# The GpSimd engine's share of the last post-norm residual update in a two-layer encoder step

A Trainium2 kernel in raw Bass, reviewed for correctness before it was run.

## The reference

~~~python
import math
import jax, jax.numpy as jnp
from jax import lax
import numpy as np
D_MODEL = 1024
BATCH = 1
SEQ = 1024
DEPTH = 2
DEC_BATCH = 1
DEC_SEQ = 64
PAST_LEN = 256
CHUNK = 64
Q_BLOCK = 128
N_EVEN = (DEPTH + 1) // 2
N_ODD = DEPTH // 2
HEAD_DIM = 64
H_A = 4
DK_A = HEAD_DIM
DV_A = 2 * HEAD_DIM
H_B = 8
DK_B = HEAD_DIM
H_C = D_MODEL // HEAD_DIM
C_PAST_CHUNKS = 8
C_BAND_PAST = C_PAST_CHUNKS * CHUNK
REL_CLIP = 256
D_FF = 4 * D_MODEL
NORM_EPS = 1e-6
A_QK = H_A * 2 * DK_A
A_V = H_A * DV_A
B_QK = H_B * DK_B
D_IN_EVEN = 2 * A_QK + A_V + 3 * B_QK + H_B
D_MIX = A_V + B_QK
NEG_INF = -1e30
kernel_name = 'hybrid_streaming_encoder_step'
def rmsnorm(x, g):
    xf = x.astype(jnp.float32)
    y = xf * lax.rsqrt(jnp.mean(xf * xf, axis=-1, keepdims=True) + NORM_EPS)
    return (y * g.astype(jnp.float32)).astype(x.dtype)
def alibi_slopes():
    return 2.0 ** (-8.0 * jnp.arange(1, H_A + 1, dtype=jnp.float32) / H_A)
def diff_attention(q, k, v, q_pos, k_pos, lam):
    s = jnp.einsum('bqhmd,bkhmd->bmhqk', q, k).astype(jnp.float32) * (DK_A ** -0.5)
    dist = jnp.abs(q_pos[:, None] - k_pos[None, :]).astype(jnp.float32)
    bias = -alibi_slopes()[:, None, None] * dist
    visible = (k_pos[None, :] // CHUNK) <= (q_pos[:, None] // CHUNK)
    p = jax.nn.softmax(jnp.where(visible, s + bias, NEG_INF), axis=-1)
    w = p[:, 0] - lam * p[:, 1]
    return jnp.einsum('bhqk,bkhd->bqhd', w.astype(v.dtype), v)
def forgetting_attention(q, k, v, cum_q, cum_k, q_pos, k_pos):
    s = jnp.einsum('bqhd,bkhd->bhqk', q, k).astype(jnp.float32) * (DK_B ** -0.5)
    decay = jnp.swapaxes(cum_q, 1, 2)[..., :, None] - jnp.swapaxes(cum_k, 1, 2)[..., None, :]
    visible = k_pos[None, :] <= q_pos[:, None]
    p = jax.nn.softmax(jnp.where(visible, s + decay, NEG_INF), axis=-1)
    return jnp.einsum('bhqk,bkhd->bqhd', p.astype(v.dtype), v)
def chunk_band_attention(q, k, v, q_pos, k_pos, table):
    s = jnp.einsum('bqhd,bkhd->bhqk', q, k).astype(jnp.float32) * (HEAD_DIM ** -0.5)
    rel = jnp.clip(q_pos[:, None] - k_pos[None, :], -REL_CLIP, REL_CLIP) + REL_CLIP
    bias = table.astype(jnp.float32)[:, rel]
    qc = q_pos[:, None] // CHUNK
    kc = k_pos[None, :] // CHUNK
    visible = (k_pos[None, :] >= 0) & (kc <= qc) & (kc >= qc - C_PAST_CHUNKS)
    p = jax.nn.softmax(jnp.where(visible, s + bias, NEG_INF), axis=-1)
    return jnp.einsum('bhqk,bkhd->bqhd', p.astype(v.dtype), v)
def diff_lambda(lq1, lk1, lq2, lk2, lam_init):
    f = jnp.float32
    return (jnp.exp(jnp.sum(lq1.astype(f) * lk1.astype(f)))
            - jnp.exp(jnp.sum(lq2.astype(f) * lk2.astype(f))) + lam_init)
def even_project(h, w_in, b_f):
    B, T, _ = h.shape
    z = h @ w_in
    cuts = np.cumsum([A_QK, A_QK, A_V, B_QK, B_QK, B_QK]).tolist()
    qa, ka, va, qb, kb, vb, fz = jnp.split(z, cuts, axis=-1)
    qa = qa.reshape(B, T, H_A, 2, DK_A)
    ka = ka.reshape(B, T, H_A, 2 * DK_A)
    va = va.reshape(B, T, H_A, DV_A)
    qb = qb.reshape(B, T, H_B, DK_B)
    kb = kb.reshape(B, T, H_B, DK_B)
    vb = vb.reshape(B, T, H_B, DK_B)
    logf = jax.nn.log_sigmoid(fz.astype(jnp.float32) + b_f.astype(jnp.float32))
    return qa, ka, va, qb, kb, vb, logf
def even_merge(oa, ob, subln_g, lam_init, w_out):
    B, T = oa.shape[:2]
    oa = rmsnorm(oa, subln_g) * (1.0 - lam_init)
    o = jnp.concatenate([oa.reshape(B, T, A_V), ob.reshape(B, T, B_QK)], axis=-1)
    return o @ w_out
def even_mixer_prompt(h, w_in, b_f, lam, subln_g, lam_init, w_out):
    B, T, _ = h.shape
    qa, ka, va, qb, kb, vb, logf = even_project(h, w_in, b_f)
    cum = jnp.cumsum(logf, axis=1)
    pos = jnp.arange(T, dtype=jnp.int32)
    ka5 = ka.reshape(B, T, H_A, 2, DK_A)
    def block(i):
        start = i * Q_BLOCK
        q_pos = start + jnp.arange(Q_BLOCK, dtype=jnp.int32)
        oa = diff_attention(lax.dynamic_slice_in_dim(qa, start, Q_BLOCK, axis=1), ka5, va, q_pos, pos, lam)
        ob = forgetting_attention(lax.dynamic_slice_in_dim(qb, start, Q_BLOCK, axis=1), kb, vb,
                                  lax.dynamic_slice_in_dim(cum, start, Q_BLOCK, axis=1), cum, q_pos, pos)
        return oa, ob
    oa, ob = lax.map(block, jnp.arange(T // Q_BLOCK, dtype=jnp.int32))
    oa = jnp.moveaxis(oa, 0, 1).reshape(B, T, H_A, DV_A)
    ob = jnp.moveaxis(ob, 0, 1).reshape(B, T, H_B, DK_B)
    return even_merge(oa, ob, subln_g, lam_init, w_out), (ka, va, kb, vb, logf)
def even_mixer_sample(h, c_ka, c_va, c_kb, c_vb, c_logf, w_in, b_f, lam, subln_g, lam_init, w_out):
    B, T, _ = h.shape
    P = c_ka.shape[1]
    qa, ka, va, qb, kb, vb, logf = even_project(h, w_in, b_f)
    ka_all = jnp.concatenate([c_ka, ka], axis=1).reshape(B, P + T, H_A, 2, DK_A)
    va_all = jnp.concatenate([c_va, va], axis=1)
    kb_all = jnp.concatenate([c_kb, kb], axis=1)
    vb_all = jnp.concatenate([c_vb, vb], axis=1)
    cum = jnp.cumsum(jnp.concatenate([c_logf.astype(jnp.float32), logf], axis=1), axis=1)
    q_pos = P + jnp.arange(T, dtype=jnp.int32)
    k_pos = jnp.arange(P + T, dtype=jnp.int32)
    oa = diff_attention(qa, ka_all, va_all, q_pos, k_pos, lam)
    ob = forgetting_attention(qb, kb_all, vb_all, cum[:, P:], cum, q_pos, k_pos)
    return even_merge(oa, ob, subln_g, lam_init, w_out), (ka, va, kb, vb, logf)
def odd_project(h, w_in):
    B, T, _ = h.shape
    q, k, v = jnp.split(h @ w_in, 3, axis=-1)
    return (q.reshape(B, T, H_C, HEAD_DIM), k.reshape(B, T, H_C, HEAD_DIM), v.reshape(B, T, H_C, HEAD_DIM))
def odd_mixer_prompt(h, w_in, table, w_out):
    B, T, _ = h.shape
    q, k, v = odd_project(h, w_in)
    pad = ((0, 0), (C_BAND_PAST, 0), (0, 0), (0, 0))
    kp = jnp.pad(k, pad)
    vp = jnp.pad(v, pad)
    band = C_BAND_PAST + CHUNK
    def chunk_fn(c):
        start = c * CHUNK
        q_pos = start + jnp.arange(CHUNK, dtype=jnp.int32)
        k_pos = start - C_BAND_PAST + jnp.arange(band, dtype=jnp.int32)
        return chunk_band_attention(lax.dynamic_slice_in_dim(q, start, CHUNK, axis=1),
                                    lax.dynamic_slice_in_dim(kp, start, band, axis=1),
                                    lax.dynamic_slice_in_dim(vp, start, band, axis=1),
                                    q_pos, k_pos, table)
    o = lax.map(chunk_fn, jnp.arange(T // CHUNK, dtype=jnp.int32))
    o = jnp.moveaxis(o, 0, 1).reshape(B, T, D_MODEL)
    W = min(C_BAND_PAST, T)
    return o @ w_out, (k[:, T - W:], v[:, T - W:])
def odd_mixer_sample(h, c_k, c_v, past_len, w_in, table, w_out):
    B, T, _ = h.shape
    W = c_k.shape[1]
    q, k, v = odd_project(h, w_in)
    k_all = jnp.concatenate([c_k, k], axis=1)
    v_all = jnp.concatenate([c_v, v], axis=1)
    q_pos = past_len + jnp.arange(T, dtype=jnp.int32)
    k_pos = past_len - W + jnp.arange(W + T, dtype=jnp.int32)
    o = chunk_band_attention(q, k_all, v_all, q_pos, k_pos, table).reshape(B, T, D_MODEL)
    return o @ w_out, (k_all[:, T:], v_all[:, T:])
def squared_relu_mlp(h, w_up, w_down):
    u = jax.nn.relu(h @ w_up)
    return (u * u) @ w_down
def setup_inputs(seed: int = 0) -> dict:
    key = jax.random.key(seed)
    ks = jax.random.split(key, 32)
    def nrm(k, shape, scale=1.0):
        return scale * jax.random.normal(k, shape, jnp.float32)
    w_c = min(C_BAND_PAST, PAST_LEN)
    return {
        'x_prompt': nrm(ks[0], (BATCH, SEQ, D_MODEL)),
        'x_sample': nrm(ks[1], (DEC_BATCH, DEC_SEQ, D_MODEL)),
        'cache_a_k': nrm(ks[2], (N_EVEN, DEC_BATCH, PAST_LEN, H_A, 2 * DK_A)),
        'cache_a_v': nrm(ks[3], (N_EVEN, DEC_BATCH, PAST_LEN, H_A, DV_A)),
        'cache_b_k': nrm(ks[4], (N_EVEN, DEC_BATCH, PAST_LEN, H_B, DK_B)),
        'cache_b_v': nrm(ks[5], (N_EVEN, DEC_BATCH, PAST_LEN, H_B, DK_B)),
        'cache_b_logf': jax.nn.log_sigmoid(2.0 + nrm(ks[6], (N_EVEN, DEC_BATCH, PAST_LEN, H_B), 0.5)),
        'cache_c_k': nrm(ks[7], (N_ODD, DEC_BATCH, w_c, H_C, HEAD_DIM)),
        'cache_c_v': nrm(ks[8], (N_ODD, DEC_BATCH, w_c, H_C, HEAD_DIM)),
        'w_in_even': nrm(ks[9], (N_EVEN, D_MODEL, D_IN_EVEN), D_MODEL ** -0.5),
        'b_forget': 2.0 + nrm(ks[10], (N_EVEN, H_B), 0.1),
        'lam_q1': nrm(ks[11], (N_EVEN, DK_A), 0.1),
        'lam_k1': nrm(ks[12], (N_EVEN, DK_A), 0.1),
        'lam_q2': nrm(ks[13], (N_EVEN, DK_A), 0.1),
        'lam_k2': nrm(ks[14], (N_EVEN, DK_A), 0.1),
        'subln_g': 1.0 + nrm(ks[15], (N_EVEN, DV_A), 0.05),
        'w_out_even': nrm(ks[16], (N_EVEN, D_MIX, D_MODEL), D_MIX ** -0.5),
        'w_in_odd': nrm(ks[17], (N_ODD, D_MODEL, 3 * D_MODEL), D_MODEL ** -0.5),
        'rel_bias': nrm(ks[18], (N_ODD, H_C, 2 * REL_CLIP + 1), 0.5),
        'w_out_odd': nrm(ks[19], (N_ODD, D_MODEL, D_MODEL), D_MODEL ** -0.5),
        'g_pre_mix': 1.0 + nrm(ks[20], (DEPTH, D_MODEL), 0.05),
        'g_post_mix': 1.0 + nrm(ks[21], (DEPTH, D_MODEL), 0.05),
        'g_pre_ffn': 1.0 + nrm(ks[22], (DEPTH, D_MODEL), 0.05),
        'g_post_ffn': 1.0 + nrm(ks[23], (DEPTH, D_MODEL), 0.05),
        'w_ffn_up': nrm(ks[24], (DEPTH, D_MODEL, D_FF), D_MODEL ** -0.5),
        'w_ffn_down': nrm(ks[25], (DEPTH, D_FF, D_MODEL), D_FF ** -0.5),
    }
def reference(x_prompt, x_sample, cache_a_k, cache_a_v, cache_b_k, cache_b_v, cache_b_logf,
              cache_c_k, cache_c_v, w_in_even, b_forget, lam_q1, lam_k1, lam_q2, lam_k2,
              subln_g, w_out_even, w_in_odd, rel_bias, w_out_odd, g_pre_mix, g_post_mix,
              g_pre_ffn, g_post_ffn, w_ffn_up, w_ffn_down):
    past_len = cache_b_logf.shape[2]
    xp, xs = x_prompt, x_sample
    even_p, even_s, odd_p, odd_s = [], [], [], []
    for l in range(DEPTH):
        hp = rmsnorm(xp, g_pre_mix[l])
        hs = rmsnorm(xs, g_pre_mix[l])
        if l % 2 == 0:
            e = l // 2
            lam_init = 0.8 - 0.6 * math.exp(-0.3 * l)
            lam = diff_lambda(lam_q1[e], lam_k1[e], lam_q2[e], lam_k2[e], lam_init)
            mp, rp = even_mixer_prompt(hp, w_in_even[e], b_forget[e], lam, subln_g[e], lam_init, w_out_even[e])
            ms, rs = even_mixer_sample(hs, cache_a_k[e], cache_a_v[e], cache_b_k[e], cache_b_v[e], cache_b_logf[e],
                                       w_in_even[e], b_forget[e], lam, subln_g[e], lam_init, w_out_even[e])
            even_p.append(rp)
            even_s.append(rs)
        else:
            o = l // 2
            mp, rp = odd_mixer_prompt(hp, w_in_odd[o], rel_bias[o], w_out_odd[o])
            ms, rs = odd_mixer_sample(hs, cache_c_k[o], cache_c_v[o], past_len, w_in_odd[o], rel_bias[o], w_out_odd[o])
            odd_p.append(rp)
            odd_s.append(rs)
        xp = xp + rmsnorm(mp, g_post_mix[l])
        xs = xs + rmsnorm(ms, g_post_mix[l])
        xp = xp + rmsnorm(squared_relu_mlp(rmsnorm(xp, g_pre_ffn[l]), w_ffn_up[l], w_ffn_down[l]), g_post_ffn[l])
        xs = xs + rmsnorm(squared_relu_mlp(rmsnorm(xs, g_pre_ffn[l]), w_ffn_up[l], w_ffn_down[l]), g_post_ffn[l])
    new_pa_k = jnp.stack([r[0] for r in even_p])
    new_pa_v = jnp.stack([r[1] for r in even_p])
    new_pb_k = jnp.stack([r[2] for r in even_p])
    new_pb_v = jnp.stack([r[3] for r in even_p])
    new_pb_logf = jnp.stack([r[4] for r in even_p])
    new_pc_k = jnp.stack([r[0] for r in odd_p])
    new_pc_v = jnp.stack([r[1] for r in odd_p])
    new_sa_k = jnp.stack([r[0] for r in even_s])
    new_sa_v = jnp.stack([r[1] for r in even_s])
    new_sb_k = jnp.stack([r[2] for r in even_s])
    new_sb_v = jnp.stack([r[3] for r in even_s])
    new_sb_logf = jnp.stack([r[4] for r in even_s])
    new_sc_k = jnp.stack([r[0] for r in odd_s])
    new_sc_v = jnp.stack([r[1] for r in odd_s])
    return (xp, xs, new_pa_k, new_pa_v, new_pb_k, new_pb_v, new_pb_logf, new_pc_k, new_pc_v,
            new_sa_k, new_sa_v, new_sb_k, new_sb_v, new_sb_logf, new_sc_k, new_sc_v)
_drawn_inputs = setup_inputs
def setup_inputs(seed=0):
    import zlib
    import numpy as np
    out = dict(_drawn_inputs(seed))
    spreads = {}
    factors = {}
    for name, (base, spread) in spreads.items():
        noise = np.random.default_rng([zlib.crc32(name.encode()), seed]).standard_normal(out[name].shape)
        drawn = base * np.exp(spread * noise) if base else spread * noise
        out[name] = __import__('jax').numpy.asarray(drawn.astype(out[name].dtype))
    for name, factor in factors.items():
        out[name] = (out[name] * factor).astype(out[name].dtype)
    return out
~~~

## The kernel before

This version deadlocked:

~~~text
DeadlockException: Deadlock detected!
simulate(): machine quiescent with 5 timeline(s) still parked — deadlock:
  core 0 I-1467: parked on SemWait { wait: SyncWait { sync_type: semaphore, id: 180, ant_name: Some("s_xu"), wait_mode: sem_ge_imm, wait_value: Some(22), wait_reg: None }, receive_overhead_ns: 8 }
  core 0 I-17058: parked on SemWait { wait: SyncWait { sync_type: semaphore, id: 97, ant_name: Some("barrier_Pool_Activation_PE_DVE_SP_release"), wait_mode: sem_ge_imm, wait_value: Some(1), wait_reg: None }, receive_overhead_ns: 4 }
  core 0 I-17060: parked on SemWait { wait: SyncWait { sync_type: semaphore, id: 97, ant_name: Some("barrier_Pool_Activation_PE_DVE_SP_release"), wait_mode: sem_ge_imm, wait_value: Some(1), wait_reg: None }, receive_overhead_ns: 12 }
  core 0 I-17062: parked on SemWait { wait: SyncWait { sync_type: semaphore, id: 97, ant_name: Some("barrier_Pool_Activation_PE_DVE_SP_release"), wait_mode: sem_ge_imm, wait_value: Some(1), wait_reg: None }, receive_overhead_ns: 11 }
  core 0 I-796: parked on SemWait { wait: SyncWait { sync_type: semaphore, id: 163, ant_name: Some("s_xst1"), wait_mode: sem_ge_imm, wait_value: Some(64), wait_reg: None }, receive_overhead_ns: 0 }
  The program has branches, so an instruction said to be still to come may never run.
[cut]
~~~

Parts that the change does not touch are left out, as marked.

~~~python
import concourse.bass as bass
from concourse import mybir
from contextlib import ExitStack, contextmanager
P = 128
D_MODEL, D_FF = 1024, 4096
KT_D = D_MODEL // P
N_PROMPT, N_SAMPLE, N_CACHE = 1024, 64, 256
TOK = N_PROMPT + N_SAMPLE
CHUNKS = [(0, 384), (384, 384), (768, 320)]
GROUPS = 8
FF_GROUPS = 8
KCOLS = N_PROMPT + N_CACHE + N_SAMPLE
QCOLS = TOK + 64
C_BAND = 640
SAMPLE = 8
SLOTS = [[7], [6], [5], [4], [3, 2], [1, SAMPLE], [0]]
SLOTS_LAST = [[2], [1], [0], [5], [4], [3], [7], [6], [SAMPLE]]
SLOT_END = {"A": [28, 56, 82, 106, 132, 156, 174, 194, 216],
            "B": [28, 56, 82, 106, 132, 156, 174, 194, 216],
            "C": [26, 50, 74, 98, 122, 146, 170, 194, 216],
            "last": [0, 14, 30, 46, 63, 85, 107, 129, 150, 171, 192]}
VALUES_AT = 4
PRODUCTS = {k: [(t, m) for t in range(9) for m in range(3 * KT_D)] for k in "ABC"}
# ... lines 24 to 33 left out
NEG = -1e30
EPS = 1e-6
LAM_INIT = 0.2
N_MM = 3 * KT_D
# ... lines 38 to 72 left out
STAGE = [0, 1, 2, 0]
# ... lines 74 to 81 left out
FROM_ONE = ("S", "ttr", "T", "tA", "tD", "pv", "oe", "oa", "ot", "ost")
# ... lines 83 to 126 left out
SECTIONS, TOTALS, UNITS = make_sections()
def section(kind, layer, last=False):
    return next(s for s in SECTIONS if s.kind == kind and s.layer == layer and (not last or s.last))
NORMS = {0: dict(pre=("pre_mix", 0)), 1: dict(post=("post_mix", 0), pre=("pre_ffn", 0)),
         2: dict(post=("post_ffn", 0), pre=("pre_mix", 1)), 3: dict(post=("post_mix", 1), pre=("pre_ffn", 1)),
         4: dict(post=("post_ffn", 1))}
JOBS = [(n, c, part) for n in range(5)
        for c, part in (((0, "post"), (0, "pre"), (1, "post"), (2, "post"), (1, "pre"), (2, "pre")) if n % 2 else
                        ((0, "post"), (1, "post"), (0, "pre"), (2, "post"), (1, "pre"), (2, "pre"))) if part in NORMS[n]]
GAINS = [(which, layer) for which in ("pre_mix", "post_mix", "pre_ffn", "post_ffn") for layer in (0, 1)]
def nth_of(n, c, part):
    return [j for j in JOBS if j[2] == part].index((n, c, part))
AFTER_OUT = {
# ... lines 140 to 146 left out
AFTER_FF = {
# ... lines 148 to 154 left out
AT_END = {
    "act": dict(post_rq=(1.2, 6.05, 9.2)),
    "dve": dict(post_st=(1.7, 6.6, 9.05), post_m0=(1.75, 6.9, 9.75), post_a0=(1.8, 8.1, 9.8), post_m1=(2.75, 9.1, 10.75), post_a1=(2.8, 99, 10.8)),
    "pe": dict(post_stat=(0.75, 5.75, 8.75)),
    "pool": dict(post_load=(-2.9, -2.8, -2.7), post_store=(3.6, 9.5), post_a1=(99, 9.3)),
}
LAST_TICK = 13
def norm_pieces(engine, n, start, end):
    plan = AT_END if n == 4 else AFTER_OUT if n % 2 else AFTER_FF
    at = [(t, c, what) for what, ticks in plan[engine].items() for c, t in enumerate(ticks)]
    return [(c, what) for t, c, what in sorted(at) if start <= t < end]
SQUARES = {1: 2 * KT_D, 2: 3 * KT_D, 3: 2 * KT_D, 4: 3 * KT_D}
def squares_at(n, t=0):
# ... lines 168 to 172 left out
NORM_ON = 9
NORM_ON_FF = 5
OUT_TICK = 11
def build_program(nc, x_in, w_in, gains_in, subg_in, bf_in, lam_in, kcache, vcache, logf_cache, alibi, rel_bias,
                  ident_in, below_in, above_in, y_out, k_out, v_out, logf_out, vband_out):
    f32, f32r, bf16 = mybir.dt.float32, mybir.dt.float32r, mybir.dt.bfloat16
    ALU, ACT, AX = mybir.AluOpType, mybir.ActivationFunctionType, mybir.AxisListType
    ctx = ExitStack()
    with ctx:
# ... lines 182 to 190 left out
        XH, XL = own("XH", [P, 8 * TOK], f32r), own("XL", [P, 8 * TOK], f32r)
        WH = [own(f"WH{s}", [P, 8 * P], f32r) for s in range(4)]
        WL = [own(f"WL{s}", [P, 8 * P], f32r) for s in range(4)]
        WS = [own(f"WS{s}", [P, 8 * P]) for s in range(3)]
        ident, mean = own("ident", [P, P]), own("mean", [P, P])
        below, above = own("below", [P, 192], bf16, 2), own("above", [P, 192], bf16, 2)
        G = own("G", [P, 8 * KT_D])
        RB = own("RB", [P, TOK])
        subg, bF, nlam = own("subg", [P, 1]), own("bF", [8, 1]), own("nlam", [P, 1])
        halfpow, eps = own("halfpow", [P, 1]), own("eps", [P, 1])
        NM, L, RI = (own(n, [P, 8]) for n in ("NM", "L", "RI"))
        stats = own("stats", [P, 14])
        CS, MS, RSO = (stats[:, 4 * n:4 * n + 4] for n in range(3))
# ... lines 204 to 206 left out
        XRES, _ = place("XRES", r, [P, 8 * TOK])
        U, _ = place("U", r, [P, 8 * TOK], f32r)
        ACC, z = place("ACC", r + xb, [P, 8 * TOK])
        QT, z1 = place("QT", z, [P, TOK])
        KT, z1 = place("KT", z1, [P, KCOLS])
        VT, z1 = place("VT", z1, [P, TOK])
        TU, z2 = place("TU", z, [P, 2, 384])
        TS, _ = place("TS", z2, [P, 2, 384])
        SQ, z1 = place("SQ", z1, [P, 2, 384])
        OC0, _ = place("OC0", z, [P, KT_D * CHUNKS[0][1]])
        PSO = RB
# ... lines 218 to 231 left out
        ZF, _ = place("ZF", f0, [8, KCOLS])
        FA, _ = place("FA", f0 + KCOLS * 4, [8, KCOLS])
# ... lines 234 to 239 left out
        NC, _ = place("NC", f0 - KCOLS * 4, [8, KCOLS])
        RB0, _ = place("RB0", z + (TOK + KCOLS + 384) * 4, [16, 513])
        RB1, _ = place("RB1", z + (2 * TOK + KCOLS) * 4, [16, 768])
        x_scr = [nc.dram_tensor(f"x_scr{n}", (P, 8 * TOK), f32).ap() for n in range(3)]
        o_scr = nc.dram_tensor("o_scr", (GROUPS, P, TOK), f32).ap()
        nc_scr = nc.dram_tensor("nc_scr", (8, KCOLS), f32).ap()
        rel_t = nc.dram_tensor("rel_scr", (16, 768), f32)
        toep_scr = nc.dram_tensor("toep_scr", (16, P, C_BAND), f32).ap()
        ps = ctx.enter_context(nc.psum_tensor("ps", [P, 8, 512], f32))
        def semaphore(name):
            return ctx.enter_context(nc.semaphore("s_" + name))
# ... lines 251 to 258 left out
        sem = {n: semaphore(n) for n in names}
        sem.update({n: semaphore(n) for n in (
            "x0q hq lq wha wla fin x0h xi0 xi1 xi2 evG zz sq0 red xl0 xl1 xl2 xst0 xst1 xst2 "
            "sqo sum sqx tr ps sta zr zs nu rf gn ym ya yst xs xu hh hl").split()})
        sem.update({n: semaphore(n) for n in "gain const pad ones fz fabs fexp flog fl flogf fscan fst fnc lamdot lamexp lam rbias rel rels toep vb".split()})
        block = ctx.enter_context(nc.Block())
# ... lines 265 to 280 left out
        def norms_over(eng, first_attention):
            n = 0 if first_attention.layer == 0 else 2
            for name, each in (("hl", 2), ("ps", 1)):
                wait(eng, name, each * (nth_of(n, 2, "pre") + 1))
            eng.wait_ge(sem["rf"], JOBS.index((n, 2, "pre")) + 1)
            for c in range(3):
# ... lines 287 to 304 left out
        def _(sp):
# ... lines 306 to 330 left out
            for sec in SECTIONS:
                if sec.kind == "T0":
# ... lines 333 to 336 left out
                    if sec.layer == 0:
# ... lines 338 to 342 left out
                        sp.dma_start(rel_t.ap(), RB1[:, :]).then_inc(sem["rels"], 16)
                elif sec.kind == "ATT":
                    first = sec.g0 % GROUPS == 0
                    if first:
                        norms_over(sp, sec)
                    def bias(sec, i):
# ... lines 349 to 356 left out
                        for m in range(2):
                            if sec.att == "B":
                                row = bass.AP(nc_scr.tensor, (2 * (g - 4) + m) * KCOLS, [[0, P], [1, KCOLS]])
                                sp.dma_start(BIAS[:, m, :], row).then_inc(sem["bias"], 16)
                            elif sec.att == "C":
                                sp.dma_start(BIAS[:, m, 0:C_BAND], toep_scr[2 * (g - 8) + m, :, :]).then_inc(sem["bias"], 16)
                    def values(sec, i):
                        wait(sp, "pv", sec.at(i, "pv"))
                        sp.dma_start(V[:, 8:10, :], vcache[sec.g0 + i, :, :, :]).then_inc(sem["vc"], 16)
                    for i in range(sec.reps):
# ... lines 367 to 396 left out
                                sp.wait_ge(sem["D"], sec.at(i, "D", 7))
                                heads(0, 0, 0, 6)
                            values(*after)
                            x = "oa" if sec.att == "A" else "oe"
                            sp.wait_ge(sem[x], sec.at(i, x, 9))
                            sp.dma_start(o_scr[g % GROUPS, :, :], OT[:, :]).then_inc(sem["ost"], 16)
                        else:
                            heads(2, 1, 0, 7)
                            heads(3, 2, 0, 7)
                            load_quad(sec, i, 1)
                            load_quad(sec, i, 5)
                elif sec.kind == "OUT":
                    load_quad(sec, None, 0)
                    load_quad(sec, None, 4)
                else:
                    with runs(sp, sec) as i:
                        load_quad(sec, i, 0)
                        load_quad(sec, i, 4, sec.nxt)
            o, w = CHUNKS[2]
            for k in range(0, KT_D, 2):
                sp.wait_ge(sem["ya"], k // 2 + 1)
                sp.dma_start(y_out[:, 8 * o + k * w:8 * o + (k + 2) * w], ct(ACC, 2, k, 2)).then_inc(sem["yst"], 16)
            sp.wait_ge(sem["yst"], 64)
            for name in ("kst", "vst", "ost"):
                sp.wait_ge(sem[name], TOTALS[name])
            sp.wait_ge(sem["fst"], 32)
            sp.wait_ge(sem["fnc"], 16)
            sp.wait_ge(sem["toep"], 16)
            sp.wait_ge(sem["vb"], 16)
            for c in range(3):
                sp.wait_ge(sem[f"xst{c}"], 48 if c == 2 else 64)
        @block.gpsimd
        def _(pool):
            def lo_unit(sec, i, k, u):
                pool.wait_ge(sem["whi"], sec.pick(i, sec.loaded + k + 1, sec.per["wlo"]))
                pool.tensor_tensor(WL[u][:, :], WS[STAGE[u]][:, :], WH[u][:, :].bitcast(f32), ALU.subtract)\
                    .then_inc(sem["wlo"], 1)
            def norm(n, c, what):
                o, w = CHUNKS[c]
                cols = slice(8 * o, 8 * (o + w))
                if what == "post_load" and n in (2, 4):
                    pool.wait_ge(sem["D"], section("FF", n // 2 - 1, True).at(None, "D", 12 + (8 * (c + 1) if n == 2 else 0)))
                    pool.wait_ge(sem[f"xst{c}"], 16 * (n - 1))
                    dst = ct(XRES, c, 0, 8) if n == 2 else ct(XH, c, 0, 8).bitcast(f32)
                    pool.dma_start(dst, x_scr[n - 2][:, cols]).then_inc(sem[f"xl{c}"], 16)
                elif what == "post_store":
                    pool.wait_ge(sem["xu"], 2 * nth_of(n, c, "post") + 2)
                    if n == 4:
                        pool.dma_start(y_out[:, cols], ct(ACC, c, 0, 8)).then_inc(sem[f"xst{c}"], 16)
                    else:
                        pool.dma_start(x_scr[n - 1][:, cols], ct(XRES, c, 0, 8)).then_inc(sem[f"xst{c}"], 16)
            def norm_at(n, tick):
                for c, what in norm_pieces("pool", n, tick, tick + 1):
                    norm(n, c, what)
            def sum_square(n, t):
                c, first = square_of(n, t)
                o, w = CHUNKS[c]
                pool.wait_ge(sem["sqo"], squares_at(n, t + 1))
                if first:
                    pool.tensor_copy(PSO[:, o:o + w], SQ[:, t % 2, 0:w]).then_inc(sem["sum"], 1)
                else:
                    pool.wait_ge(sem["sum"], squares_at(n, t))
                    pool.tensor_tensor(PSO[:, o:o + w], PSO[:, o:o + w], SQ[:, t % 2, 0:w], ALU.add).then_inc(sem["sum"], 1)
            pool.memset(mean[:, :], 0.5 / D_MODEL).then_inc(sem["ones"], 1)
            pool.memset(eps[:, :], EPS).then_inc(sem["ones"], 1)
            pool.memset(halfpow[:, :], -0.5).then_inc(sem["ones"], 1)
            pool.wait_ge(sem["ones"], 3)
            pool.wait_ge(sem["ps"], 3)
            pool.memset(ZZ[:, :], 0.0).then_inc(sem["zz"], 1)
            for sec in SECTIONS:
                if sec.kind == "T0":
                    for s in range(9 if sec.layer == 1 else 0):
                        norm_at(2, NORM_ON + s)
                elif sec.kind == "ATT":
                    if sec.g0 % GROUPS == 0:
                        norms_over(pool, sec)
                        pool.memset(Qh[:, TOK:QCOLS].bitcast(f32), 0.0).then_inc(sem["pad"], 1)
                        pool.memset(Ql[:, TOK:QCOLS].bitcast(f32), 0.0).then_inc(sem["pad"], 1)
                        if sec.layer == 0:
                            pool.wait_ge(sem["flogf"], 2)
                            pool.dma_start(logf_out[:, 0:N_PROMPT], LF[:, 0:N_PROMPT]).then_inc(sem["fst"], 16)
                            pool.dma_start(logf_out[:, N_PROMPT:TOK], LF[:, N_PROMPT + N_CACHE:]).then_inc(sem["fst"], 16)
                            pool.wait_ge(sem["fscan"], 2)
                            pool.dma_start(nc_scr, NC[:, :]).then_inc(sem["fnc"], 16)
                    with runs(pool, sec) as i:
                        def rstd(k):
                            s, j = sec.spot(k)
                            q = 2 * (s % 2) + j
                            pool.wait_ge(sem["ms"], sec.at(i, "ms", k + 1))
                            pool.tensor_tensor(RSO[:, q:q + 1], MS[:, q:q + 1], halfpow[:, 0:1], ALU.pow)\
                                .then_inc(sem["rs"], 1)
# ... lines 488 to 493 left out
                        else:
                            def lo_outputs(c):
                                if c == 0:
                                    pool.wait_ge(sem["olo"], sec.at(i, "olo", 3))
                                for o in range(0 if c else 3, 7):
                                    pool.wait_ge(sem["ohi"], sec.at(i, "ohi", 7 * c + o + 1))
                                    pool.tensor_tensor(ct(XL, c, o), ct(XL, c, o).bitcast(f32), ct(XH, c, o).bitcast(f32), ALU.subtract)\
                                        .then_inc(sem["olo"], 1)
                            lo_outputs(0)
# ... lines 503 to 507 left out
                            for k in range(3, 9):
                                lo_unit(sec, i, k, (k - 1) % 4)
                elif sec.kind == "OUT":
                    n = 1 + 2 * sec.layer
                    for c, (t0, w) in enumerate(CHUNKS):
# ... lines 513 to 518 left out
                        src = x_in if n == 1 else x_scr[1]
                        pool.dma_start(ct(XRES, c, 0, 8), src[:, 8 * t0:8 * (t0 + w)]).then_inc(sem[f"xl{c}"], 16)
                    for t in range(16):
                        sum_square(n, t)
# ... lines 523 to 544 left out
        def _(act):
            def hi_unit(sec, i, k, u, uses, release):
# ... lines 547 to 549 left out
                act.copy(WH[u][:, :], WS[st][:, :]).then_inc(sem["whi"], 1)
            def norm(n, c, what):
                w = CHUNKS[c][1]
                h = int(what[-1]) if what[-1].isdigit() else 0
                if what.endswith("rq"):
                    j, cols = JOBS.index((n, c, what[:-3])), slice(CHUNKS[c][0], CHUNKS[c][0] + w)
                    act.wait_ge(sem["sta"], j + 1)
                    act.activation(RB[:, cols], ps[:, 6 + j % 2, 0:w], ACT.Abs_reciprocal_sqrt, bias=eps[:, 0:1], scale=2.0).then_inc(sem["zr"], 1)
# ... lines 558 to 564 left out
                else:
                    act.wait_ge(sem["xu"], 2 * nth_of(n, c, "post") + h + 1)
                if what[:-1] == "pre_sq":
                    act.activation(ct(ACC, c, 4 * h, 4), ct(XRES, c, 4 * h, 4), ACT.Square).then_inc(sem["sqx"], 1)
                else:
                    for k in range(4 * h, 4 * h + 4):
                        ins = act.activation(ct(XH, c, k), ct(XRES, c, k), ACT.Copy, scale=gain(NORMS[n]["pre"], k))
                    ins.then_inc(sem["hh"], 1)
            def norm_at(n, tick):
                for c, what in norm_pieces("act", n, tick, tick + 1):
                    norm(n, c, what)
            def square(n, t, src):
                wait(act, "sum", squares_at(n, t - 1))
# ... lines 578 to 585 left out
            for k in range(2):
                ins = act.activation(ct(XH, 0, k), ct(XRES, 0, k), ACT.Copy, scale=gain(("pre_mix", 0), k))
            ins.then_inc(sem["hq"], 1)
            act.wait_ge(sem["ld0"], 16)
            act.copy(WH[0][:, 0:4 * P], WS[0][:, 0:4 * P]).then_inc(sem["wha"], 1)
            act.wait_ge(sem["x0h"], 16)
            for k in range(2, 4):
                ins = act.activation(ct(XH, 0, k), ct(XRES, 0, k), ACT.Copy, scale=gain(("pre_mix", 0), k))
            ins.then_inc(sem["hh"], 1)
            act.copy(WH[0][:, 4 * P:], WS[0][:, 4 * P:]).then_inc(sem["whi"], 1)
# ... lines 596 to 617 left out
            for sec in SECTIONS:
                if sec.kind == "T0":
# ... lines 620 to 627 left out
                    for s in range(9 if sec.layer == 1 else 0):
                        if s in (6, 7):
                            hi_unit(sec, None, s - 6, s - 6, 1, sec.at(None, "D", s + 1))
                        norm_at(2, NORM_ON + s)
                elif sec.kind == "ATT":
                    kind = sec.att
                    if sec.g0 % GROUPS == 0:
# ... lines 635 to 645 left out
                    with runs(act, sec) as i:
# ... lines 647 to 667 left out
                        def output_hi(c, o):
                            n = 1 + c if c else o // 6
                            act.wait_ge(sem[f"os{n}"], sec.at(i, f"os{n}", 16))
                            act.copy(ct(XH, c, o), ct(XL, c, o).bitcast(f32)).then_inc(sem["ohi"], 1)
                        def last_output_hi(c):
                            t0, w = CHUNKS[c]
                            act.wait_ge(sem["oe"], sec.at(i, "oe", 3 * (c + 1)))
                            act.wait_ge(sem["D"], sec.at(i, "D"))
                            act.copy(ct(XH, c, 7), OT[:, t0:t0 + w]).then_inc(sem["o7h"], 1)
                        def empty_step(t):
                            act.wait_ge(sem["D"], sec.at(i, "D", t + 1))
# ... lines 679 to 745 left out
                        else:
                            act.wait_ge(sem["evA"], sec.at(i, "evA", 8))
                            for h in range(2):
                                act.activation(ct(ACC, 0, 4 * h, 4), OC0[:, 4 * h * CHUNKS[0][1]:4 * (h + 1) * CHUNKS[0][1]], ACT.Square)\
                                    .then_inc(sem["sq0"], 1)
                elif sec.kind == "OUT":
                    for t in range(16):
                        q, c, u = t // 8, 1 + t % 8 // 4, t % 4
                        w = CHUNKS[c][1]
                        act.wait_ge(sem["D"], sec.at(None, "D", t + 1))
                        square(1 + 2 * sec.layer, t, ps[:, (t + 2) % 6, 0:w]).then_inc(sem["sqo"], 1)
                        act.activation(ct(ACC, c, 4 * q + u), ps[:, (t + 2) % 6, 0:w], ACT.Copy, scale=gain(("post_mix", sec.layer), 4 * q + u))\
                            .then_inc(sem["evA"], 1)
                        if c == 2:
# ... lines 760 to 762 left out
                else:
                    with runs(act, sec) as i:
# ... lines 765 to 775 left out
                        def gains(t):
                            for v in (2 * t, 2 * t + 1):
                                act.wait_ge(sem["sqo"], squares_at(2 + 2 * sec.layer, v + 1))
                                acc = ct(ACC, t // 4, v % 8)
                                act.activation(acc, acc, ACT.Copy, scale=gain(("post_ffn", sec.layer), v % 8)).then_inc(sem["gn"], 1)
                        for t in range(12):
# ... lines 782 to 785 left out
                            for v in (2 * t, 2 * t + 1) if sec.last else ():
                                act.wait_ge(sem["evD"], sec.at(i, "evD", 12 + v + 1))
                                square(2 + 2 * sec.layer, v, ct(ACC, c, v % 8)).then_inc(sem["sqo"], 1)
                            if sec.last and t:
                                gains(t - 1)
# ... lines 791 to 798 left out
        def _(dve):
            def factor(c, k):
                o, w = CHUNKS[c]
                return RB[:, o:o + w].rearrange("p (k w) -> p k w", k=1).to_broadcast([P, k, w])
            def norm(n, c, what):
                part, step = what.split("_")
                w = CHUNKS[c][1]
                j = JOBS.index((n, c, part))
                cols = slice(CHUNKS[c][0], CHUNKS[c][0] + w)
                if step == "red0":
                    dve.wait_ge(sem["sqx"], 2 * nth_of(n, c, "pre") + 2)
                    dve.tensor_tensor(ct(ACC, c, 0, 4), ct(ACC, c, 0, 4), ct(ACC, c, 4, 4), ALU.add).then_inc(sem["tr"], 1)
                elif step == "red1":
                    k = nth_of(n, c, "pre")
                    dve.wait_ge(sem["tr"], 2 * k + 1)
                    dve.tensor_tensor(ct(ACC, c, 0, 2), ct(ACC, c, 0, 2), ct(ACC, c, 2, 2), ALU.add).then_inc(sem["tr"], 1)
                    if k:
                        dve.wait_ge(sem["sta"], [m for m, job in enumerate(JOBS) if job[2] == "pre"][k - 1] + 1)
                    dve.wait_ge(sem["tr"], 2 * k + 2)
                    dve.tensor_tensor(PSX[:, 0:w], ct(ACC, c, 0), ct(ACC, c, 1), ALU.add).then_inc(sem["ps"], 1)
                elif step == "st":
                    dve.wait_ge(sem["zs"], j + 1)
                    dve.scalar_tensor_tensor(out=ZZH[:, j % 2, 0:w], in0=ps[:, 6 + j % 2, 0:w], scalar=0.5 * EPS, in1=ZZH[:, j % 2, 0:w],
                                             op0=ALU.add, op1=ALU.mult).then_inc(sem["nu"], 1)
                    dve.wait_ge(sem["nu"], j + 1)
                    dve.scalar_tensor_tensor(out=RB[:, cols], in0=ZZH[:, j % 2, 0:w], scalar=-1.5, in1=RB[:, cols],
                                             op0=ALU.add, op1=ALU.mult).then_inc(sem["rf"], 1)
                elif (n, c) == (4, 2) and step in ("m0", "a0", "m1", "a1"):
                    if step == "m0":
                        dve.wait_ge(sem["rf"], j + 1)
# ... lines 829 to 831 left out
                    if step[0] == "m":
                        for k1 in (k, k + 2):
                            acc = ct(ACC, c, k1, 2).rearrange("p (k w) -> p k w", k=2)
                            dve.tensor_tensor(acc, acc, factor(c, 2), ALU.mult).then_inc(sem["ym"], 1)
                            dve.wait_ge(sem["ym"], k1 // 2 + 1)
                            dve.tensor_tensor(ct(ACC, c, k1, 2), ct(XH, c, k1, 2).bitcast(f32), ct(ACC, c, k1, 2), ALU.subtract).then_inc(sem["ya"], 1)
                elif n == 4 and step in ("m0", "m1"):
                    h = int(step[1])
                    dve.wait_ge(sem["rf"], j + 1)
                    dve.wait_ge(sem["gn"], 24 + 8 * c + 4 * h + 4)
                    acc = ct(ACC, c, 4 * h, 4).rearrange("p (k w) -> p k w", k=4)
                    dve.tensor_tensor(acc, acc, factor(c, 4), ALU.mult).then_inc(sem["xs"], 1)
                elif n == 4 and step in ("a0", "a1"):
                    h, k0 = int(step[1]), nth_of(n, c, "post")
                    dve.wait_ge(sem["xs"], 2 * k0 + h + 1)
                    dve.wait_ge(sem[f"xl{c}"], 16 * n)
                    dve.tensor_tensor(ct(ACC, c, 4 * h, 4), ct(XH, c, 4 * h, 4).bitcast(f32), ct(ACC, c, 4 * h, 4), ALU.subtract).then_inc(sem["xu"], 1)
                elif step in ("x0", "x1"):
                    h, k0 = int(step[1]), nth_of(n, c, "post")
                    dve.wait_ge(sem["rf"], j + 1)
                    if n % 2:
# ... lines 853 to 855 left out
                    if n % 2 and c == 0:
                        for k in range(4 * h, 4 * h + 4):
                            ins = dve.scalar_tensor_tensor(out=ct(ACC, c, k), in0=oc0(k), scalar=gain(NORMS[n]["post"], k),
                                                           in1=RB[:, cols], op0=ALU.mult, op1=ALU.mult)
                    else:
                        acc = ct(ACC, c, 4 * h, 4).rearrange("p (k w) -> p k w", k=4)
                        ins = dve.tensor_tensor(acc, acc, factor(c, 4), ALU.mult)
                    ins.then_inc(sem["xs"], 1)
                    dve.wait_ge(sem["xs"], 2 * k0 + h + 1)
                    dve.wait_ge(sem[f"xl{c}"], 16 * n)
                    dve.tensor_tensor(ct(XRES, c, 4 * h, 4), ct(XRES, c, 4 * h, 4), ct(ACC, c, 4 * h, 4), ALU.subtract).then_inc(sem["xu"], 1)
                elif step in ("lo", "lo0", "lo1"):
                    for h in range(2) if step == "lo" else (int(step[2]),):
                        dve.wait_ge(sem["hh"], 2 * nth_of(n, c, "pre") + h + 1)
                        for k in range(4 * h, 4 * h + 4):
                            ins = dve.scalar_tensor_tensor(out=ct(XL, c, k), in0=ct(XRES, c, k), scalar=gain(NORMS[n]["pre"], k),
                                                           in1=ct(XH, c, k).bitcast(f32), op0=ALU.mult, op1=ALU.subtract)
                        ins.then_inc(sem["hl"], 1)
            def norm_at(n, tick):
                for c, what in norm_pieces("dve", n, tick, tick + 1):
                    norm(n, c, what)
            def scaled(n, c):
                dve.wait_ge(sem["rf"], JOBS.index((n, c, "pre")) + 1)
            def empty_qkv(c, u, bank):
                t0, w = CHUNKS[c]
                if u == 0:
                    dve.scalar_tensor_tensor(out=QT[:, t0:t0 + w], in0=bank[:, 0:w], scalar=0.125, in1=RB[:, t0:t0 + w],
                                             op0=ALU.mult, op1=ALU.mult).then_inc(sem["evD"], 1)
                elif u == 1 and c < 2:
                    dve.scalar_tensor_tensor(out=KT[:, t0:t0 + w], in0=bank[:, 0:w], scalar=-1.0, in1=RB[:, t0:t0 + w],
                                             op0=ALU.mult, op1=ALU.mult).then_inc(sem["evD"], 1)
                elif u == 1:
                    dve.scalar_tensor_tensor(out=KT[:, t0:N_PROMPT], in0=bank[:, 0:N_PROMPT - t0], scalar=-1.0, in1=RB[:, t0:N_PROMPT],
                                             op0=ALU.mult, op1=ALU.mult)
# ... lines 890 to 897 left out
            def low_weights(n, u):
                dve.wait_ge(sem["whi"], n + 1)
                wait(dve, "wlo", n)
                dve.tensor_tensor(WL[u][:, :], WS[STAGE[u]][:, :], WH[u][:, :].bitcast(f32), ALU.subtract).then_inc(sem["wlo"], 1)
            def statistics(c, what):
                for step in what.split():
                    norm(0, c, "pre_" + step)
            def low_first(k0):
                dve.wait_ge(sem["hh" if k0 else "hq"], 1)
                for k in range(k0, k0 + 2):
                    ins = dve.scalar_tensor_tensor(out=ct(XL, 0, k), in0=ct(XRES, 0, k), scalar=gain(("pre_mix", 0), k),
                                                   in1=ct(XH, 0, k).bitcast(f32), op0=ALU.mult, op1=ALU.subtract)
                ins.then_inc(sem["hl" if k0 else "lq"], 1)
                half = slice(2 * k0 * P, 2 * k0 * P + 4 * P)
                dve.wait_ge(sem["whi" if k0 else "wha"], 1)
                dve.tensor_tensor(WL[0][:, half], WS[0][:, half], WH[0][:, half].bitcast(f32), ALU.subtract)\
                    .then_inc(sem["wlo" if k0 else "wla"], 1)
            low_first(0)
# ... lines 916 to 926 left out
            for sec in SECTIONS:
                if sec.kind == "T0" and sec.layer == 0:
# ... lines 929 to 960 left out
                    dve.wait_ge(sem["lamexp"], 1)
                    dve.tensor_tensor(nlam[:, :], LP[:, 1:2], LP[:, 0:1], ALU.subtract).then_inc(sem["lam"], 1)
                    dve.wait_ge(sem["lam"], 2)
                    dve.tensor_scalar(nlam[:, :], nlam[:, :], -LAM_INIT, None, ALU.add).then_inc(sem["lam"], 1)
                    empty_start(10)
                    dve.wait_ge(sem["flog"], 1)
                    for t0, t1, to in ((0, N_PROMPT, 0), (N_PROMPT, TOK, N_PROMPT + N_CACHE)):
                        dve.scalar_tensor_tensor(out=LF[:, to:to + t1 - t0], in0=ZF[:, t0:t1], scalar=0.0, in1=FA[:, t0:t1],
                                                 op0=ALU.min, op1=ALU.subtract).then_inc(sem["flogf"], 1)
                elif sec.kind == "T0":
                    def empty_next(*steps):
                        for s in steps:
                            dve.wait_ge(sem["D"], sec.at(None, "D", s + 1))
                            scaled(2, s // 3)
                            empty_qkv(s // 3, s % 3, ps[:, s % 6, :])
                    def pieces(c, what):
                        for step in what.split():
                            norm(2, c, step)
                    pieces(1, "pre_lo0 pre_lo1")
# ... lines 980 to 987 left out
                    empty_next(4, 5, 6, 7)
                elif sec.kind == "ATT":
                    kind = sec.att
                    def scan(t0, t1):
# ... lines 992 to 994 left out
                    def low_queries(n):
                        dve.wait_ge(sem["qkhi"], n)
                        dve.tensor_tensor(Ql[:, 0:TOK], QT[:, :], Qh[:, 0:TOK].bitcast(f32), ALU.subtract).then_inc(sem["qklo"], 1)
                    def low_keys(n):
                        dve.wait_ge(sem["qkhi"], n)
                        dve.tensor_tensor(Kl[:, :], KT[:, :], Kh[:, :].bitcast(f32), ALU.subtract).then_inc(sem["qklo"], 1)
                    if sec.g0 % GROUPS == 0:
                        norms_over(dve, sec)
# ... lines 1003 to 1015 left out
                    with runs(dve, sec) as i:
# ... lines 1017 to 1071 left out
                        def empty_dense(t):
                            u, c = t // 3, t % 3
                            dve.wait_ge(sem["D"], sec.at(i, "D", t + 1))
                            if u == 0:
                                dve.wait_ge(sem["qkhi"], sec.at(i, "qkhi", 1))
                            elif u == 1:
                                dve.wait_ge(sem["qkhi"], sec.at(i, "qkhi", 2))
                                dve.wait_ge(sem["kst"], sec.at(i, "kst", 16))
# ... lines 1080 to 1089 left out
                        def low_unit(u):
                            n = sec.pick(i, sec.loaded + u, sec.per["wlo"])
                            dve.wait_ge(sem["whi"], n + 1)
                            dve.wait_ge(sem["wlo"], n)
                            dve.tensor_tensor(WL[u][:, :], WS[u][:, :], WH[u][:, :].bitcast(f32), ALU.subtract).then_inc(sem["wlo"], 1)
                        dve.wait_ge(sem["bias"], sec.at(i, "bias", sec.per["bias"]))
                        if kind == "C":
# ... lines 1097 to 1101 left out
                        for s in range(len(sec.slots) + 2):
# ... lines 1103 to 1107 left out
                            if s == 0:
                                dve.wait_ge(sem["T"], sec.at(i, "T", 1))
                                for o in range(-1, 3):
# ... lines 1111 to 1115 left out
                                    dve.wait_ge(sem["ohi"], sec.at(i, "ohi", o + 1))
                                    dve.tensor_tensor(ct(XL, 0, o), ct(XL, 0, o).bitcast(f32), ct(XH, 0, o).bitcast(f32), ALU.subtract)\
                                        .then_inc(sem["olo"], 1)
                            for k in sec.blocks(s - 2):
# ... lines 1120 to 1127 left out
                            if not sec.proj and s in (4, 8, 10):
                                c = (s - 3) // 3
                                t0, w = CHUNKS[c]
                                dve.wait_ge(sem["o7h"], sec.at(i, "o7h", c + 1))
                                dve.tensor_tensor(ct(XL, c, 7), OT[:, t0:t0 + w], ct(XH, c, 7).bitcast(f32), ALU.subtract)\
                                    .then_inc(sem["o7l"], 1)
                            if kind == "A":
# ... lines 1135 to 1145 left out
                            if sec.proj:
                                for t in steps_in(sec.pace, s):
                                    empty_dense(t)
                elif sec.kind == "OUT":
                    dve.wait_ge(sem["sq0"], 2 * (sec.layer + 1))
                    for k in (4, 2, 1):
                        wait(dve, "red", 3 * sec.layer + (0, 2, 1, 0, 0)[k])
                        out = ct(ACC, 0, 0, k) if k > 1 else PSO[:, 0:CHUNKS[0][1]]
                        dve.tensor_tensor(out, ct(ACC, 0, 0, k), ct(ACC, 0, k, k), ALU.add).then_inc(sem["red"], 1)
                    for t in range(16):
                        norm_at(1 + 2 * sec.layer, t - OUT_TICK)
                        if t >= 12:
                            low_weights(sec.loaded + t - 8, t - 12)
                elif sec.kind == "FF":
                    with runs(dve, sec) as i:
                        for t in range(12):
# ... lines 1162 to 1174 left out
                            dve.wait_ge(sem["uhi"], sec.at(i, "uhi", t + 1))
                            dve.tensor_tensor(ct(U, c, 4 + u), TS[:, t % 2, 0:w], ct(U, c, u).bitcast(f32), ALU.subtract)\
                                .then_inc(sem["uu"], 1)
                            if sec.f == 0:
                                norm_at(1 + 2 * sec.layer, NORM_ON_FF + t)
                        for t in range(12):
                            c, u = t // 4, t % 4
                            w = CHUNKS[c][1]
                            for v in (2 * t, 2 * t + 1):
                                dve.wait_ge(sem["D"], sec.at(i, "D", 12 + v + 1))
                                acc = ct(ACC, c, 2 * u + v % 2)
                                if sec.f == 0:
                                    dve.tensor_copy(acc, ps[:, v % 6, 0:w]).then_inc(sem["evD"], 1)
# ... lines 1188 to 1205 left out
        def _(pe):
            def norm(n, c, what):
                part, step = what.split("_")
                w, j = CHUNKS[c][1], JOBS.index((n, c, part))
                if step == "stat":
                    if part == "post":
                        src = PSO[:, CHUNKS[c][0]:CHUNKS[c][0] + w]
                        if n % 2 and c == 0:
# ... lines 1214 to 1216 left out
                    else:
                        src = PSX[:, 0:w]
                        pe.wait_ge(sem["ps"], nth_of(n, c, "pre") + 1)
                    wait(pe, "nu", j - 1)
                    pe.matmul(ps[:, 6 + j % 2, 0:w], mean[:, :], src, start=True, stop=True).then_inc(sem["sta"], 1)
# ... lines 1222 to 1238 left out
            def h_ready(n, c):
                pe.wait_ge(sem["hl"], 2 * nth_of(n, c, "pre") + 2)
            for name in ("S", "T", "pv", "ot"):
                pe.nop().then_inc(sem[name], 1)
# ... lines 1243 to 1469 left out
def kernel(**inputs):
# ... lines 1471 to 1510 left out
    under = np.tile(np.arange(192)[None, :] <= np.arange(64, P)[:, None], (2, 1))
# ... lines 1512 to 1522 left out
    for name, v in arrays.items():
        arrays[name] = v = np.ascontiguousarray(v)
        args[name] = nc.dram_tensor(name, v.shape, mybir.dt.from_np(v.dtype), kind="ExternalInput").ap()
    for name, shape in outputs.items():
        args[name] = nc.dram_tensor(name, shape, mybir.dt.float32, kind="ExternalOutput").ap()
# ... lines 1528 to 1546 left out
~~~

## The change

The closing post-FFN norm of the kernel splits its residual updates between VectorE and GpSimd, following the `AT_END` schedule. For the middle token chunk, VectorE scales both halves of `ACC` by the norm factor and subtracts the first half from the reloaded residual. GpSimd now carries out the `post_a1` step that the schedule gives it: it waits for the scaled second half and the reloaded residual, subtracts, and counts on `xu`. The store of that chunk to `y_out` follows on the same queue, while VectorE moves on to the last chunk.

~~~diff
--- before.py
+++ after.py
@@ -438,8 +438,12 @@
                     pool.wait_ge(sem["D"], section("FF", n // 2 - 1, True).at(None, "D", 12 + (8 * (c + 1) if n == 2 else 0)))
                     pool.wait_ge(sem[f"xst{c}"], 16 * (n - 1))
                     dst = ct(XRES, c, 0, 8) if n == 2 else ct(XH, c, 0, 8).bitcast(f32)
                     pool.dma_start(dst, x_scr[n - 2][:, cols]).then_inc(sem[f"xl{c}"], 16)
+                elif what == "post_a1":
+                    pool.wait_ge(sem["xs"], 2 * nth_of(n, c, "post") + 2)
+                    pool.wait_ge(sem[f"xl{c}"], 16 * n)
+                    pool.tensor_tensor(ct(ACC, c, 4, 4), ct(XH, c, 4, 4).bitcast(f32), ct(ACC, c, 4, 4), ALU.subtract).then_inc(sem["xu"], 1)
                 elif what == "post_store":
                     pool.wait_ge(sem["xu"], 2 * nth_of(n, c, "post") + 2)
                     if n == 4:
                         pool.dma_start(y_out[:, cols], ct(ACC, c, 0, 8)).then_inc(sem[f"xst{c}"], 16)
~~~

## The check

The check is the build for the chip, then a run in the instruction-level simulator with its race detector on. The run must end, and the outputs must be finite and agree with the reference within bounds. The ways it can end:

A. it passes
B. a data race: two accesses to the same memory (SBUF, PSUM or DRAM) that nothing orders, a PSUM bank conflict among them
C. a semaphore race: a wait that different increments can meet, or an increment or clear that is not ordered with a wait and can change what the wait sees
D. deadlock or hang: instructions wait on each other for ever, whether the build finds the cycle, the simulator stops, or the run times out
E. NaN or inf turns up in an output or on the way
F. wrong values: finite, but they differ from the reference by more than the check allows
G. a read of memory that was never written or still holds another tile's data, or an access out of bounds
H. the build refuses the kernel: no space, an operand or instruction that the hardware rules do not allow, or a check of the builder such as low-precision accumulation
I. the chip stops the program with an error

## The review, before the run

The earlier stop is explained by the plan. `AT_END["dve"]` has `post_a1=(2.8, 99, 10.8)`, and tick 99 never comes, so VectorE skips chunk 1. `AT_END["pool"]` has `post_a1=(99, 9.3)`, but the GpSimd `norm` had no branch for it. `xu` therefore ended at 21 while the store waited for 22.

**Counts on `xu`.** The post jobs are numbered 0 to 11, and (4, 0), (4, 1), (4, 2) are 9, 10, 11. Norms 1 to 3 give 18 increments. Chunk 0 adds two on VectorE (20). Chunk 1 adds `a0` on VectorE (21) and `a1` on GpSimd (22). Chunk 2 takes the `(n, c) == (4, 2)` branch and counts on `ym` and `ya` instead. The total is 22, which meets `2 * nth_of(n, c, "post") + 2` for chunk 1.

**Counts on `xs` and `xl1`.** The new wait on `xs` is 2*10+2 = 22. Increments are 18, then `m0`/`m1` of chunk 0 (20) and of chunk 1 (22), all from VectorE. `xl1` must reach 64; VectorE's `a0` already waits for the same value.

**Deadlock.** GpSimd now stops first at 9.3, waiting for VectorE's `m1` at 9.1. The next GpSimd entry is the store at 9.5, so nothing lies between the two. In the earlier run GpSimd was parked at that store while three other engines stood at the final barrier. SP had passed its `yst` wait and reached `xst1`. So nothing up to VectorE's last instruction needs GpSimd beyond this point, and `m1` will run. After the store, `xst1` is 48 + 16 = 64, as SP expects.

**Semaphore race on `xu`.** This is the place that deserves the least trust, because `xu` now has two incrementing engines. VectorE's order is `m0` (6.9), `a0` (8.1), `m1` (9.1). GpSimd's increment needs `xs` at 22, which comes from `m1`, so `a0` has counted first. This rests on VectorE completing in order, as the kernel already assumes where only the last of four instructions carries `ins.then_inc`. The wait for 20 (chunk 0 store, tick 3.6) precedes GpSimd's increment in its own queue, so that increment cannot meet it. The wait for 22 needs every increment there is. ScalarE's waits on `xu` concern earlier norms and stop at 18.

**Data races.**
- `ACC` chunk 1, columns 4 to 7: ScalarE's gains come before `m1` through `gn`, `m1` comes before GpSimd through `xs`, and the store DMA follows through `xu`, which also covers GpSimd's own write.
- `ACC` chunk 1, columns 0 to 3: written by `a0` alone at this stage and covered by the same wait for 22.
- `XH` chunk 1: filled by GpSimd's own `post_load` DMA. The wait on `xl1` orders it, and VectorE's `a0` only reads it.
- `RB` is not touched by the new instruction, and `sum_square` works on `SQ` and `PSO`.

**Operands.** Both inputs and the output are SBUF views of [128, 4*384] in fp32. `lo_outputs` already uses a GpSimd `tensor_tensor` subtract with an `XH` view bitcast to f32. No PSUM operand appears, which matters because the Trainium skill's page "GPSIMD Engine Reference" says this engine cannot access PSUM.

**Numerics.** The expression is VectorE's `a1` moved unchanged: residual minus scaled output, with the factor negated in `RB`. Chunk, half and sign agree.

**Dispatch.** `elif what == "post_a1"` sits between two distinct names, and the chunk 0 entry at 99 is never reached. The `post_load` branch is as before.

What remains open is the code left out: GpSimd's final tick loop, and chunk 2's three hidden lines on VectorE. The earlier run reached tick 9 and finished chunk 2, so both at least execute.

Chances: A 0.87, B 0.03, C 0.03, D 0.02, E 0.005, F 0.03, G 0.005, H 0.008, I 0.002.
Forecast: A.

## The result

The version passed the check. It also gave the right result on a Trainium2 chip.

## Why

**What the earlier run settles.** It stopped with one instruction waiting for `s_xu` at 22, one for `s_xst1` at 64, and three at the final barrier. By the code, the first is GpSimd in `post_store` of chunk 1 and the second is SP in its last loop. SP reaches that loop only after `sp.wait_ge(sem["yst"], 64)`, so VectorE had already finished chunk 2. One increment of `xu` was missing, and the change supplies it.

**The count.** Post jobs are numbered 0 to 11, and chunk 1 of norm 4 is number 10. Norms 1 to 3 give 18 increments of `xu`. Chunk 0 gives two more on VectorE, chunk 1 gives one on VectorE (`a0`) and now one on GpSimd. That is 22, which is `2 * nth_of(n, c, "post") + 2`. Chunk 2 counts on `ym` and `ya`. Had the plan also kept a VectorE tick for this step below the last one, the subtraction would have been done twice and `xu` would have passed 22. The 99 in `post_a1=(2.8, 99, 10.8)` prevents that.

**The input from VectorE.** `pool.wait_ge(sem["xs"], 2 * nth_of(n, c, "post") + 2)` waits for 22: 18 from norms 1 to 3, two from chunk 0, two from `m0` and `m1` of chunk 1. A `+ 1` would have let GpSimd go after `m0`, while `m1` was still to scale blocks 4 to 7 of that chunk in `ACC`.

**The reloaded residual.** `pool.wait_ge(sem[f"xl{c}"], 16 * n)` asks for 64, the fourth load of that chunk. GpSimd issued the load itself, but issuing a DMA does not mean that the data has landed. Without this line only an indirect order through VectorE's `a0`, which makes the same wait, would have remained.

**The store.** It waits for 22 on `xu`, so both halves are written first, GpSimd's own included. Dropping that wait because producer and store share a queue would leave the DMA unordered with the subtraction.

**Queue order.** In code order on GpSimd the subtraction (9.3) precedes the store (9.5). On VectorE the chunk 1 steps run `m0` (6.9), `a0` (8.1), `m1` (9.1). GpSimd waits for `m1`. The stopped run shows VectorE getting past that point although GpSimd never got past its store, so no cycle closes. If the two GpSimd ticks were exchanged, the store would wait for an increment that stands behind it in the same queue.

**Two engines on one semaphore.** GpSimd's increment needs `xs` at 22, so it follows `m1`, which VectorE issues after `a0`. The store waits for all 22, so the order of the last two would not matter to it. The chunk 0 store, which waits for 20, stands earlier in GpSimd's own queue. ScalarE's printed wait on `xu` belongs to norms with a `pre` part and stops at 18.

**Not settled.** The extra VectorE tick, the exchanged ticks, the smaller wait and the dropped waits were not run. GpSimd's last tick loop and three lines of VectorE's chunk 2 branch are left out, so their part is known only through the stop of the earlier run and the outcome of this one.

## On a chip

Here the chip run also gave the right result. In general a simulator pass does not show how long the GpSimd subtraction takes there: the Trainium skill's SBUF page says that GpSimd and VectorE share a port pair, and that VectorE instructions with two SBUF inputs contend with GpSimd reads. That rests on the skill page; no timing is shown.

## The review in hindsight

The forecast was right. Two steps decided it. The first was the count of `xu` over all norms: 18, then 20, 21 and 22, with chunk 2 excluded because it counts on `ym` and `ya`. The second was reading the earlier stop as evidence: SP had passed `yst`, three engines stood at the barrier, so VectorE's `m1` does not depend on GpSimd getting past its new wait.

The review gave most doubt to the two incrementing engines on `xu` and closed it with the order through `xs` and with the fact that the wait for 22 needs every increment. The order through `xs` leans on VectorE completing in order, but the argument did not need it: for the store, either order of the last two increments ends at 22. The sentence on the final wait already held the stronger reason. No other flaw of weight shows.

## What to carry to other kernels

When a schedule table moves a step from one engine to another, check that the new engine has a branch for that name, that the old engine skips it, and that the total on the shared semaphore comes out the same. Then give the moved step its own waits for every input, and make a following store wait for the step's completion even when both sit on one queue. A deadlock report from the version before is evidence: the engines that reached the end show which work does not depend on what the parked engine had still to do.
